# Re-planned PSUM pairs and group order for the MLA up-projections, with bank-release waits and scratch ordering in the residual and MLP stages

A Trainium2 kernel in raw Bass, reviewed for correctness before it was run.

## The reference

~~~python
import math
import jax, jax.numpy as jnp
from jax import lax
import numpy as np
D_MODEL = 2048
BATCH = 1
SEQ = 256
DEPTH = 1
CHUNK = 64
Q_BLOCK = 128
MLA_HEADS = 8
MLA_Q_LORA = 512
MLA_KV_LORA = 256
MLA_NOPE = 128
MLA_ROPE = 64
MLA_V = 128
ROPE_THETA = 10000.0
FOX_HEADS = 8
FOX_HEAD_DIM = 128
D_FF = 4 * D_MODEL
EPS = 1e-6
OFF_CQ = 0
OFF_CKV = OFF_CQ + MLA_Q_LORA
OFF_KR = OFF_CKV + MLA_KV_LORA
OFF_FQ = OFF_KR + MLA_ROPE
OFF_FK = OFF_FQ + FOX_HEADS * FOX_HEAD_DIM
OFF_FV = OFF_FK + FOX_HEADS * FOX_HEAD_DIM
OFF_FF = OFF_FV + FOX_HEADS * FOX_HEAD_DIM
OFF_G = OFF_FF + FOX_HEADS
D_IN = OFF_G + 2 * D_MODEL
kernel_name = "hybrid_mla_fox_gated_block"
def rmsnorm(x, g):
    xf = x.astype(jnp.float32)
    y = xf * lax.rsqrt(jnp.mean(xf * xf, axis=-1, keepdims=True) + EPS)
    return (y * g.astype(jnp.float32)).astype(x.dtype)
def rope_tables(seq_len):
    pos = jnp.arange(seq_len, dtype=jnp.float32)
    inv = 1.0 / (ROPE_THETA ** (jnp.arange(0, MLA_ROPE, 2, dtype=jnp.float32) / MLA_ROPE))
    ang = pos[:, None] * inv[None, :]
    return jnp.cos(ang), jnp.sin(ang)
def apply_rope(x, cos, sin):
    half = x.shape[-1] // 2
    x1, x2 = x[..., :half], x[..., half:]
    c = cos.astype(x.dtype)
    s = sin.astype(x.dtype)
    return jnp.concatenate([x1 * c - x2 * s, x1 * s + x2 * c], axis=-1)
def block_attention(q, k, v, scale, chunk_causal, cum=None):
    B, H, S, Dq = q.shape
    Dv = v.shape[-1]
    nb = S // Q_BLOCK
    qb = q.reshape(B, H, nb, Q_BLOCK, Dq).transpose(2, 0, 1, 3, 4)
    k_pos = jnp.arange(S)
    xs = (jnp.arange(nb), qb)
    if cum is not None:
        cb = cum.reshape(B, H, nb, Q_BLOCK).transpose(2, 0, 1, 3)
        xs = xs + (cb,)
    def one_block(args):
        i, q_blk = args[0], args[1]
        s = jnp.einsum('bhqd,bhkd->bhqk', q_blk, k,
                       preferred_element_type=jnp.float32) * scale
        q_pos = i * Q_BLOCK + jnp.arange(Q_BLOCK)
        if chunk_causal:
            mask = (k_pos // CHUNK)[None, :] <= (q_pos // CHUNK)[:, None]
        else:
            mask = k_pos[None, :] <= q_pos[:, None]
        if cum is not None:
            c_blk = args[2]
            s = s + c_blk[..., :, None] - cum[:, :, None, :]
        s = jnp.where(mask, s, -jnp.inf)
        p = jax.nn.softmax(s, axis=-1)
        return jnp.einsum('bhqk,bhkd->bhqd', p.astype(v.dtype), v)
    out = lax.map(one_block, xs)
    return out.transpose(1, 2, 0, 3, 4).reshape(B, H, S, Dv)
def mla_branch(proj, q_norm, w_uq, kv_norm, w_ukv, cos, sin):
    B, S, _ = proj.shape
    cq = rmsnorm(proj[..., OFF_CQ:OFF_CKV], q_norm)
    q = (cq @ w_uq).reshape(B, S, MLA_HEADS, MLA_NOPE + MLA_ROPE).transpose(0, 2, 1, 3)
    ckv = rmsnorm(proj[..., OFF_CKV:OFF_KR], kv_norm)
    kv = (ckv @ w_ukv).reshape(B, S, MLA_HEADS, MLA_NOPE + MLA_V).transpose(0, 2, 1, 3)
    k_nope, v = kv[..., :MLA_NOPE], kv[..., MLA_NOPE:]
    k_rope = apply_rope(proj[:, None, :, OFF_KR:OFF_FQ], cos, sin)
    q = jnp.concatenate([q[..., :MLA_NOPE], apply_rope(q[..., MLA_NOPE:], cos, sin)], axis=-1)
    k = jnp.concatenate(
        [k_nope, jnp.broadcast_to(k_rope, (B, MLA_HEADS, S, MLA_ROPE))], axis=-1)
    o = block_attention(q, k, v, 1.0 / math.sqrt(MLA_NOPE + MLA_ROPE), chunk_causal=True)
    return o.transpose(0, 2, 1, 3).reshape(B, S, MLA_HEADS * MLA_V)
def fox_branch(proj, f_bias):
    B, S, _ = proj.shape
    def heads(a):
        return a.reshape(B, S, FOX_HEADS, FOX_HEAD_DIM).transpose(0, 2, 1, 3)
    q = heads(proj[..., OFF_FQ:OFF_FK])
    k = heads(proj[..., OFF_FK:OFF_FV])
    v = heads(proj[..., OFF_FV:OFF_FF])
    logf = jax.nn.log_sigmoid((proj[..., OFF_FF:OFF_G] + f_bias).astype(jnp.float32))
    cum = jnp.cumsum(logf, axis=1).transpose(0, 2, 1)
    o = block_attention(q, k, v, 1.0 / math.sqrt(FOX_HEAD_DIM), chunk_causal=False, cum=cum)
    return o.transpose(0, 2, 1, 3).reshape(B, S, FOX_HEADS * FOX_HEAD_DIM)
def setup_inputs(seed: int = 0) -> dict:
    key = jax.random.key(seed)
    ks = jax.random.split(key, 20)
    f32 = jnp.float32
    def w(k, shape, fan_in):
        return jax.random.normal(k, shape, f32) * (fan_in ** -0.5)
    def gain(k, shape):
        return 1.0 + 0.02 * jax.random.normal(k, shape, f32)
    return {
        "x": jax.random.normal(ks[0], (BATCH, SEQ, D_MODEL), f32),
        "attn_norm": gain(ks[1], (DEPTH, D_MODEL)),
        "w_in": w(ks[2], (DEPTH, D_MODEL, D_IN), D_MODEL),
        "fox_f_bias": jax.random.uniform(ks[3], (DEPTH, FOX_HEADS), f32, 1.0, 6.0),
        "q_norm": gain(ks[4], (DEPTH, MLA_Q_LORA)),
        "w_uq": w(ks[5], (DEPTH, MLA_Q_LORA, MLA_HEADS * (MLA_NOPE + MLA_ROPE)), MLA_Q_LORA),
        "kv_norm": gain(ks[6], (DEPTH, MLA_KV_LORA)),
        "w_ukv": w(ks[7], (DEPTH, MLA_KV_LORA, MLA_HEADS * (MLA_NOPE + MLA_V)), MLA_KV_LORA),
        "w_mla_branch": w(ks[8], (DEPTH, MLA_HEADS * MLA_V, D_MODEL), MLA_HEADS * MLA_V),
        "w_fox_branch": w(ks[9], (DEPTH, FOX_HEADS * FOX_HEAD_DIM, D_MODEL), FOX_HEADS * FOX_HEAD_DIM),
        "w_out": w(ks[10], (DEPTH, D_MODEL, D_MODEL), D_MODEL),
        "mlp_norm": gain(ks[11], (DEPTH, D_MODEL)),
        "w_up": w(ks[12], (DEPTH, D_MODEL, D_FF), D_MODEL),
        "w_down": w(ks[13], (DEPTH, D_FF, D_MODEL), D_FF),
        "final_norm": gain(ks[14], (D_MODEL,)),
    }
def reference(x, attn_norm, w_in, fox_f_bias, q_norm, w_uq, kv_norm, w_ukv,
              w_mla_branch, w_fox_branch, w_out, mlp_norm, w_up, w_down, final_norm):
    S = x.shape[1]
    cos, sin = rope_tables(S)
    h = x
    for l in range(DEPTH):
        xn = rmsnorm(h, attn_norm[l])
        proj = xn @ w_in[l]
        y_mla = mla_branch(proj, q_norm[l], w_uq[l], kv_norm[l], w_ukv[l], cos, sin) @ w_mla_branch[l]
        y_fox = fox_branch(proj, fox_f_bias[l]) @ w_fox_branch[l]
        gates = jax.nn.sigmoid(proj[..., OFF_G:])
        g_mla, g_fox = gates[..., :D_MODEL], gates[..., D_MODEL:]
        h = h + (g_mla * y_mla + g_fox * y_fox) @ w_out[l]
        hn = rmsnorm(h, mlp_norm[l])
        u = jnp.square(jax.nn.relu(hn @ w_up[l]))
        h = h + u @ w_down[l]
    return rmsnorm(h, final_norm)
_drawn_inputs = setup_inputs
def setup_inputs(seed=0):
    import zlib
    import numpy as np
    out = dict(_drawn_inputs(seed))
    spreads = {}
    factors = {'attn_norm': 8.0, 'q_norm': 8.0, 'kv_norm': 8.0, 'mlp_norm': 9.471, 'final_norm': 7.739}
    for name, (base, spread) in spreads.items():
        noise = np.random.default_rng([zlib.crc32(name.encode()), seed]).standard_normal(out[name].shape)
        drawn = base * np.exp(spread * noise) if base else spread * noise
        out[name] = __import__('jax').numpy.asarray(drawn.astype(out[name].dtype))
    for name, factor in factors.items():
        out[name] = (out[name] * factor).astype(out[name].dtype)
    return out
~~~

## The kernel before

This version failed with a data race:

~~~text
PsumBankConflict: PSUM bank conflict (core 0): Activation READ(bank) and the earlier PE WRITE(bank) both use PSUM bank 4, partitions 0-31, and nothing orders them: the earlier instruction is PE instruction #1948 and engine Activation is only synchronized with PE instructions through #1944. Two engines may not access one 2048-byte PSUM bank within the same 32-partition quadrant at the same time, reads included and whether or not their bytes overlap (here partitions 0-127 on PE and 0-127 on Activation): the bank is one single-ported RAM per partition and the hardware does not arbitrate. On trn2 the NEFF runs to completion and NRT reports TRAINIUM_NC_ERROR_TYPE_PSUM_COLLISION (NRT_EXEC_COMPLETED_WITH_ERR, code 1004), a colliding read can return corrupted data and a colliding Activation or DVE write is mostly dropped; measured for every pairing of a PE write, an Activation read or write and a DVE read or write in one block, clean across quadrants and across banks. Order the two with a semaphore wait, or put them on different banks. (neuron-cc's scheduler fences such pairs, in a pass concourse does not run; Tile serializes the accesses to each PSUM bank.)
Prior Instruction I-3216 :  PE Matmult out=[dt.float32@bank_set+2176:[[4096, 128], [1, 256]]] in=[dt.float32@k_rope_94_set:[[512, 128], [1, 256]], dt.float32@qr_102_set+128:[[1024, 128], [1, 128]]] start_tensor_calc=False stop_tensor_calc=True tile_size=(128, 128) tile_position=(0, 0) 
[cut]
~~~

Parts that the change does not touch are left out, as marked.

~~~python
import math
from contextlib import ExitStack
import numpy as np
import concourse.bass as bass
from concourse import mybir
F32 = mybir.dt.float32
F32R = mybir.dt.float32r
ALU = mybir.AluOpType
ACT = mybir.ActivationFunctionType
AX = mybir.AxisListType
P = 128
D = 2048
T = 256
TB = T // P
CHUNK = 64
HEADS = 8
DH = 128
ROPE = 64
Q_LORA, KV_LORA = 512, 256
D_FF = 4 * D
ROPE_THETA = 10000.0
EPS = 1e-6
KT = D // P
KQ, KKV = Q_LORA // P, KV_LORA // P
OFF_CKV = Q_LORA
OFF_KR = OFF_CKV + KV_LORA
OFF_FQ = OFF_KR + ROPE
OFF_FK = OFF_FQ + HEADS * DH
OFF_FV = OFF_FK + HEADS * DH
OFF_FF = OFF_FV + HEADS * DH
OFF_G = OFF_FF + HEADS
UNIT = 1024
SLABS, COLS = 4, 256
WIDE_SLABS, WIDE = 2, 512
RING = 4
WARM_UPS = 6
MLP_PARTS = 2
FF_PART = D_FF // MLP_PARTS
FF_GROUPS = FF_PART // COLS
CHUNKS = D // WIDE
K_FF = FF_PART // P
FOX_SCALE = 1.0 / math.sqrt(DH)
MLA_SCALE = 1.0 / math.sqrt(DH + ROPE)
MASKED = -3.0e38
FF = ROPE
FEATURE, NARROW, TOKEN = "feature", "narrow", "token"
class Group:
    def __init__(self, name, g, kind, u0, units, pair):
        self.name, self.g, self.kind, self.pair = name, g, kind, pair
        self.u0, self.units, self.last = u0, units, u0 + units - 1
def make_groups():
    groups = []
    state = {"u": 0, "main": 0, "short": 0}
    def add(name, g, kind, units, pair=None, shares_unit=False):
        if pair is None:
            pair = 2 * state["main"]
            state["main"] ^= 1
        u0 = state["u"] - units if shares_unit else state["u"]
        groups.append(Group(name, g, kind, u0, units, pair))
        state["u"] = u0 + units
    def short(name, g, shares_unit=False):
        add(name, g, FEATURE, 1, 4 + 2 * state["short"], shares_unit)
        state["short"] ^= 1
    add("cq", 0, FEATURE, KT // SLABS)
    add("cq", 1, FEATURE, KT // SLABS)
    add("ckv", 0, FEATURE, KT // SLABS, 4)
    add("krff", 0, NARROW, KT // SLABS // 2, 6)
    for name in ("fq", "fk"):
        for g in range(HEADS * DH // COLS):
            add(name, g, FEATURE, KT // SLABS)
    for g in range(HEADS * DH // WIDE):
        add("fv", g, TOKEN, KT // WIDE_SLABS)
    for g in range(2 * CHUNKS):
        add("gates", g, TOKEN, KT // WIDE_SLABS)
        if g == 4:
            short("uq_nope", 0)
            short("uq_nope", 1)
        elif g == 5:
            short("uq_nope", 2)
            short("uq_nope", 3)
        elif g == 6:
            short("uq_rope", 0)
            short("uq_rope", 1)
    short("ukv_k", 0)
    short("ukv_k", 1, shares_unit=True)
    for g in range(HEADS * DH // WIDE):
        add("ukv_v", g, TOKEN, KKV // WIDE_SLABS)
    short("ukv_k", 2)
    short("ukv_k", 3, shares_unit=True)
    for name in ("y_fox", "y_mla"):
        for g in range(CHUNKS):
            add(name, g, TOKEN, HEADS // WIDE_SLABS)
    for g in range(CHUNKS):
        add("w_out", g, TOKEN, KT // WIDE_SLABS)
    for part in range(MLP_PARTS):
        for g in range(FF_GROUPS):
            add(f"up{part}", g, FEATURE, KT // SLABS)
        for g in range(CHUNKS):
            add(f"down{part}", g, TOKEN, K_FF // WIDE_SLABS)
    return groups, state["u"]
GROUPS, N_UNITS = make_groups()
BY = {(gr.name, gr.g): gr for gr in GROUPS}
def number_groups():
    n_low = n_token = n_gate = 0
    had = {}
    for gr in GROUPS:
        gr.before = had.get(gr.pair)
        had[gr.pair] = gr
        if gr.kind != TOKEN:
            gr.n, n_low = n_low, n_low + 1
        elif gr.name == "gates":
            gr.n, n_gate = n_gate, n_gate + 1
        else:
            gr.n, n_token = n_token, n_token + 1
number_groups()
TURN_M = [BY["y_mla", g + 1].u0 + 1 for g in range(3)] + [BY["w_out", 0].u0 + 2]
TURN_H = [BY["w_out", g + 1].u0 + 3 for g in range(3)] + [BY["up0", 0].u0 + 1]
def make_due():
# ... lines 119 to 121 left out
    for gr in GROUPS:
        middle = gr.u0 + gr.units // 2 - 1
        if gr.name in ("gates", "y_fox") and gr.g < 4:
            pair = gr.g if gr.name == "gates" else 4 + gr.g
            after(middle, "turned", pair)
            if gr.g < 3:
                after(middle, "scored", pair + 1)
        elif gr.name == "y_mla" and gr.g > 0:
            after(middle, "m turned", gr.g - 1)
        elif gr.name == "w_out":
            if gr.g == 0:
                after(TURN_M[3], "m turned", 3)
            else:
                after(middle, "h turned", gr.g - 1)
        elif gr.name == "up0" and gr.g == 0:
            after(middle, "h turned", 3)
        if gr.name == "cq":
            after(BY["ckv", 0].last - RING, "group", gr)
        else:
            after(gr.last - (gr.units == 1), "group", gr)
        if gr.name in ("gates", "y_fox") and gr.g < 4:
            after(gr.last, "mixed", pair)
        elif gr.name == "fv" and gr.g == 1:
            after(gr.last, "scored", 0)
        elif gr.name == "ukv_k" and gr.g == 3:
            after(gr.last, "scored", 4)
    return due
DUE = make_due()
assert all(TURN_M[g] == BY["y_mla", g + 1].u0 + 1 and TURN_H[g] == BY["w_out", g + 1].u0 + 3 for g in range(3))
C_IDENT = 0
C_MASK_FOX = C_IDENT + P
C_MASK_MLA = C_MASK_FOX + 3 * P
C_COS = C_MASK_MLA + 3 * P
C_SIN = C_COS + T
C_ONE = C_SIN + T
C_PART = C_ONE + 1
C_LEFT = C_PART + 2
C_RIGHT_M = C_LEFT + 2
C_RIGHT_N = C_RIGHT_M + HEADS
C_EPS = C_RIGHT_N + HEADS
C_COUNT = C_EPS + 1
G_ATTN = 0
G_Q = G_ATTN + KT
G_KV = G_Q + KQ
G_MLP = G_KV + KKV
G_FBIAS = G_MLP + KT
G_COUNT = G_FBIAS + 1
def constants():
# ... lines 170 to 185 left out
    for n in range(4):
        c[copy(n), C_PART + n % 2] = 1.0
        c[copy(n), C_LEFT + (0 if n >= 2 else 1)] = 1.0
        if n < 2:
            c[copy(n), C_RIGHT_M:C_RIGHT_M + HEADS] = -np.eye(HEADS)
        else:
            c[copy(n), C_RIGHT_N:C_RIGHT_N + HEADS] = np.eye(HEADS)
    c[:, C_EPS] = EPS
    return c
def program(nc, stream, x_t, x_n, consts, gains, final_gain, out_n):
    sbuf0 = (nc.sbuf_base + 511) // 512 * 512
    kib = 1024
    def at(name, offset, *shape, dt=F32):
        return nc.alloc_sbuf_tensor_at(name, [P, *shape], dt, offset=sbuf0 + offset)
    raw = at("raw", 0, RING, UNIT)
    hl = at("hl", 16 * kib, RING, 2, UNIT, dt=F32R)
    H = 48 * kib
    o_fox = at("o_fox", H, HEADS, 2, T, dt=F32R)
    resid = at("resid", H, TB, D)
    o = H + 16 * kib
    cst = at("cst", o, C_COUNT)
    gain = at("gain", o + 8 * kib, G_COUNT)
    cols = at("cols", o + 8 * kib + 512, 4, 4)
    part = at("part", o + 9 * kib, 2, 2, T)
    zsum = at("zsum", o + 13 * kib, 2, T)
    square = at("square", o + 15 * kib, WIDE)
    prob = at("prob", o + 19 * kib, 2, 3, P)
    prob_t = at("prob_t", o + 22 * kib, 2, 3, P)
    full = at("full", o + 19 * kib, 2, 2, T)
    assert C_COUNT * 4 <= 8 * kib and G_COUNT * 4 <= 512
    A = o + 25 * kib
    x_hl = at("x_hl", A, KT, 2, T, dt=F32R)
    o_mla = at("o_mla", A, HEADS, 2, T, dt=F32R)
    B = A + 32 * kib
    x_sq = at("x_sq", B, KT, T)
    qr_z = at("qr_z", B + 16 * kib, 2, 2, T)
    qr_swap = at("qr_swap", B + 20 * kib, 2, 2, T)
    fq = at("fq", B, HEADS, T)
    fk = at("fk", B + 8 * kib, HEADS, T)
    v_fox = at("v_fox", B + 16 * kib, TB, HEADS * DH)
    cq_hl = at("cq_hl", B + 24 * kib, KQ, 2, T, dt=F32R)
    qn = at("qn", B, HEADS, T)
    kn = at("kn", B + 8 * kib, HEADS, T)
    v_mla = at("v_mla", B + 16 * kib, TB, HEADS * DH)
    m_hl = at("m_hl", B, KT, 2, T, dt=F32R)
    u_hl = at("u_hl", A, K_FF, 2, T, dt=F32R)
    C = B + 32 * kib
    x_in = at("x_in", C, KT, T)
    gate = at("gate", C, 2 * CHUNKS, TB, WIDE)
    cq_z = at("cq_z", C, KQ, T)
# ... lines 236 to 249 left out
    E = C + 32 * kib
# ... lines 251 to 262 left out
    with ctx:
        sem = lambda name: ctx.enter_context(nc.semaphore(name))
        bank = ctx.enter_context(nc.psum_tensor("bank", [P, 8, 512], F32))
# ... lines 266 to 275 left out
        X_LOADED = (32, 16, 16, 16)
# ... lines 277 to 331 left out
        X_NORM, Q_NORM, KV_NORM, MLP_NORM, LAST_NORM = range(5)
        NORM_BANK = {X_NORM: 7, Q_NORM: 4, KV_NORM: 5}
# ... lines 334 to 337 left out
        FROM_X = ("cq", "ckv", "krff", "fq", "fk")
        LOW_SCALE = {"fq": FOX_SCALE, "uq_nope": MLA_SCALE, "uq_rope": MLA_SCALE}
        def slot_of(u):
            return u % RING
        def chunk(g):
            return slice(WIDE * g, WIDE * g + WIDE)
        @block.sync
        def _(sp):
# ... lines 346 to 354 left out
            for tb in range(TB):
# ... lines 356 to 358 left out
                sp.dma_start(out_n[:, tb, D // 2:], final[:, tb, D // 2:]).then_inc(stored, 16)
            sp.wait_ge(stored, 16 * 2 * TB)
        @block.gpsimd
        def _(pool):
# ... lines 363 to 371 left out
            for g in range(2):
# ... lines 373 to 377 left out
                nc.gpsimd.tensor_tensor(qr[:, 2 * g:2 * g + 2], qr_z[:, g], qr_swap[:, g],
                                        ALU.add).then_inc(query_rope_ready, 1)
            pool.wait_ge(unit_used, BY["y_fox", CHUNKS - 1].last + 1)
            pool.dma_start(resid[:], x_n).then_inc(resid_in, 16)
        @block.tensor
        def _(pe):
            def wait_for_banks(gr):
                had = gr.before
                if had is None:
                    return
                if gr.name == "uq_nope" and gr.g < 2:
                    pe.wait_ge(o_split, HEADS // 2)
                elif had.kind != TOKEN:
                    pe.wait_ge(summed, had.n + 1)
                elif had.name == "gates":
                    pe.wait_ge(gate_out, had.n + 1)
                else:
                    pe.wait_ge(token_out, had.n + 1)
            def norm_sum(norm, tiles):
                b = NORM_BANK[norm]
                if norm == X_NORM:
                    pe.wait_ge(x_squares_added, 1)
                else:
                    pe.wait_ge(q_squares_added, norm)
                for tb in range(TB):
                    for i, tile in enumerate(tiles):
                        last = nc.tensor.matmul(bank[:, b, T + tb:T + tb + 1], tile[:, tb * P:tb * P + P],
                                                cst[:, C_ONE:C_ONE + 1], start=i == 0, stop=i == len(tiles) - 1)
                last.then_inc(squares_summed, 1)
            def spread(norm):
                pe.wait_ge(rstd_col_done, norm + 1)
                for tb in range(TB):
                    last = nc.tensor.transpose(bank[:, NORM_BANK[norm], tb * P:tb * P + P],
                                               rstd_col[:, norm, tb:tb + 1].broadcast_to([P, P]),
                                               cst[:, C_IDENT:C_IDENT + P])
                last.then_inc(rstd_spread, 1)
            def high_product(ps, slot, col, x, first):
                nc.tensor.matmul(ps, hl[:, slot, 0, col:col + P], x.rearrange("p h t -> p (h t)"),
                                 start=first, stop=False)
            def low_product(ps, slot, col, x, end):
                return nc.tensor.matmul(ps[:, T:], hl[:, slot, 1, col:col + P], x[:, 0], start=False, stop=end)
            def feature_units(gr, tile, first=0, last=None, at_tile=None, before_unit=None):
                for i in range(first, gr.units if last is None else last):
# ... lines 421 to 433 left out
                    done.then_inc(unit_used, 1)
            def feature_group(gr, tile, **kw):
                wait_for_banks(gr)
                feature_units(gr, tile, **kw)
            def narrow_group(gr, tile):
                wait_for_banks(gr)
                for i in range(gr.units):
# ... lines 441 to 447 left out
                    done.then_inc(unit_used, 1)
            def key_groups(gr, other, tile):
                wait_for_banks(gr)
                wait_for_banks(other)
                u = gr.u0
                pe.wait_ge(unit_split, u + 1)
# ... lines 454 to 462 left out
            def token_units(gr, tile, first=0, last=None, before_unit=None):
                for i in range(first, gr.units if last is None else last):
# ... lines 465 to 478 left out
                    done.then_inc(unit_used, 1)
            def token_group(gr, tile, **kw):
                wait_for_banks(gr)
                token_units(gr, tile, **kw)
            def scores(i, branch):
                done = i + 4 * (branch == "mla")
                if done:
                    pe.wait_ge(max_ready, done)
                if branch == "fox":
                    pe.wait_ge(bias_ready, i + 1)
                else:
                    pe.wait_ge(key_rope_ready, 1)
                    pe.wait_ge(query_rope_ready, 1 + i // 2)
                    pe.wait_ge(summed, BY["ukv_k", i].n + 1)
                for hh in range(2):
                    h = 2 * i + hh
                    for qs, ks, c0 in ((slice(0, P), slice(0, P), 0), (slice(P, T), slice(0, T), P)):
                        dst = bank[:, 4 + hh, c0:c0 + ks.stop]
                        if branch == "fox":
                            nc.tensor.matmul(dst, fq[:, h, qs], fk[:, h, ks], start=True, stop=False)
                            last = nc.tensor.matmul(dst, left[:, qs], right[:, hh, ks], start=False, stop=True)
                        else:
                            nc.tensor.matmul(dst, qn[:, h, qs], kn[:, h, ks], start=True, stop=False)
                            last = nc.tensor.matmul(dst, qr[:, i, qs], k_rope[:, hh, ks], start=False, stop=True)
                last.then_inc(scored, 1)
            def transposes(i, branch):
                done = i + 4 * (branch == "mla")
                pe.wait_ge(prob_ready, done + 1)
                if done:
                    pe.wait_ge(o_split, done)
                for hh in range(2):
                    for piece in range(3):
                        last = nc.tensor.transpose(bank[:, 6 + hh, piece * P:piece * P + P],
                                                   prob[:, hh, piece], cst[:, C_IDENT:C_IDENT + P])
                last.then_inc(transposed, 1)
            def mix(i, branch):
                v = v_fox if branch == "fox" else v_mla
                if i == 0:
                    pe.wait_ge(token_out, BY["fv" if branch == "fox" else "ukv_v", 1].n + 1)
                pe.wait_ge(prob_t_ready, i + 4 * (branch == "mla") + 1)
                for hh in range(2):
                    cs = slice((2 * i + hh) * DH, (2 * i + hh + 1) * DH)
                    nc.tensor.matmul(bank[:, 6, hh * T:hh * T + T], v[:, 0, cs],
                                     prob_t[:, hh, 0:2].rearrange("p b q -> p (b q)"), start=True, stop=False)
                    last = nc.tensor.matmul(bank[:, 6, hh * T + P:hh * T + T], v[:, 1, cs],
                                            prob_t[:, hh, 2], start=False, stop=True)
                last.then_inc(mixed, 1)
            def attend(name, tile, branch):
                scores(0, branch)
                for i in range(4):
                    gr = BY[name, i]
                    wait_for_banks(gr)
                    token_units(gr, tile, last=gr.units // 2)
                    transposes(i, branch)
                    if i < 3:
                        scores(i + 1, branch)
                    token_units(gr, tile, first=gr.units // 2)
                    mix(i, branch)
            def turn(tile, g, pair):
                for f in range(4):
                    for tb in range(TB):
                        c0 = (f % 2) * T + tb * P
                        last = nc.tensor.transpose(bank[:, pair + f // 2, c0:c0 + P],
# ... lines 542 to 548 left out
            def turn_h(g):
                pe.wait_ge(resid_done, RESID0["w_out"] + g + 1)
                if g < 2:
                    pe.wait_ge(m_split, CHUNKS)
                else:
                    pe.wait_ge(h_split, g - 1)
# ... lines 555 to 561 left out
            def x_norm(i):
# ... lines 563 to 565 left out
                elif i == 2:
                    spread(X_NORM)
            feature_group(BY["cq", 0], x_hl, at_tile=x_ready)
            feature_group(BY["cq", 1], x_hl)
            feature_group(BY["ckv", 0], x_hl, before_unit=x_norm)
            narrow_group(BY["krff", 0], x_hl)
            feature_group(BY["fq", 0], x_hl)
            norm_sum(Q_NORM, [cq_sq[:, 0]])
            norm_sum(KV_NORM, [ckv_sq[:, 0]])
            def spread_q_kv(i):
                if i == 3:
                    spread(Q_NORM)
                    spread(KV_NORM)
            feature_group(BY["fq", 1], x_hl, before_unit=spread_q_kv)
            for g in (2, 3):
                feature_group(BY["fq", g], x_hl)
            for g in range(4):
                feature_group(BY["fk", g], x_hl)
            for g in range(2):
                token_group(BY["fv", g], x_hl)
            pe.wait_ge(scaled, BY["fk", 3].n + 1)
            attend("gates", x_hl, "fox")
            token_group(BY["gates", 4], x_hl)
            pe.wait_ge(norm_split, KQ + KKV)
            for g in (0, 1):
                feature_group(BY["uq_nope", g], cq_hl)
            token_group(BY["gates", 5], x_hl)
            for g in (2, 3):
                feature_group(BY["uq_nope", g], cq_hl)
            token_group(BY["gates", 6], x_hl)
            for g in (0, 1):
                feature_group(BY["uq_rope", g], cq_hl)
            token_group(BY["gates", 7], x_hl)
            key_groups(BY["ukv_k", 0], BY["ukv_k", 1], ckv_hl)
            for g in range(2):
                token_group(BY["ukv_v", g], ckv_hl)
            key_groups(BY["ukv_k", 2], BY["ukv_k", 3], ckv_hl)
            attend("y_fox", o_fox, "mla")
            def mla_ready(i):
                pe.wait_ge(o_split, HEADS // 2 + i + 1)
            token_group(BY["y_mla", 0], o_mla, before_unit=mla_ready)
            for g in range(1, CHUNKS):
                gr = BY["y_mla", g]
                wait_for_banks(gr)
                token_units(gr, o_mla, last=2)
                turn_m(g - 1)
                token_units(gr, o_mla, first=2)
            def m_ready(i):
                pe.wait_ge(m_split, i // 2 + 1)
            gr = BY["w_out", 0]
            wait_for_banks(gr)
            token_units(gr, m_hl, last=3, before_unit=m_ready)
            turn_m(CHUNKS - 1)
            token_units(gr, m_hl, first=3, before_unit=m_ready)
            for g in range(1, CHUNKS):
                gr = BY["w_out", g]
                wait_for_banks(gr)
# ... lines 623 to 643 left out
        def _(act):
            def unit_to_hi(u):
                slot = slot_of(u)
                act.wait_ge(unit_loaded[slot], (u // RING + 1) * 16)
                if u >= RING:
                    act.wait_ge(unit_used, u - RING + 1)
                nc.scalar.activation(hl[:, slot, 0], raw[:, slot], ACT.Copy).then_inc(unit_hi, 1)
            def low_half(gr):
                act.wait_ge(unit_used, gr.last + 1)
                if gr.n >= 2:
                    act.wait_ge(summed, gr.n - 1)
                n = 1 if gr.kind == NARROW else 2
                nc.scalar.activation(part[:, gr.n % 2, 0:n], bank[:, gr.pair:gr.pair + n, T:], ACT.Copy,
# ... lines 657 to 660 left out
            def norm_root(norm, d):
                act.wait_ge(squares_summed, norm + 1)
                root(norm, bank[:, NORM_BANK[norm], T:T + TB], d)
            def norm_his(norm, kt, src, dst, gcol):
                for k in range(kt):
                    if k % 2 == 0:
                        act.wait_ge(normed, NORMED0[norm] + k // 2 + 1)
                    nc.scalar.activation(dst[:, k, 0], src[:, k], ACT.Copy,
                                         scale=gain[:, gcol + k:gcol + k + 1]).then_inc(norm_hi, 1)
            def exps(i):
                act.wait_ge(max_ready, i + 1)
                for hh in range(2):
                    for q, piece in ((0, slice(0, 1)), (1, slice(1, 3))):
# ... lines 674 to 677 left out
            def prob_t_copy(i):
                act.wait_ge(transposed, i + 1)
                nc.scalar.activation(prob_t[:], bank[:, 6:8, 0:3 * P].rearrange("p b (k q) -> p b k q", k=3),
                                     ACT.Copy).then_inc(prob_t_ready, 1)
            def out_hi(i):
                dst = o_fox if i < 4 else o_mla
                act.wait_ge(mixed, i + 1)
                h = 2 * (i % 4)
                nc.scalar.activation(dst[:, h:h + 2, 0], bank[:, 6].rearrange("p (h t) -> p h t", h=2),
                                     ACT.Copy).then_inc(o_hi, 1)
            def gate_chunk(gr):
                act.wait_ge(unit_used, gr.last + 1)
                func = ACT.Copy if gr.g < 4 else ACT.Sigmoid
                for tb in range(TB):
                    ins = nc.scalar.activation(gate[:, gr.g, tb], bank[:, gr.pair + tb], func,
                                               scale=rstd_col[:, X_NORM, tb:tb + 1])
                ins.then_inc(gate_out, 1)
                if gr.g >= 4:
                    if gr.g == 4:
                        act.wait_ge(gate_out, 4)
                    nc.scalar.activation(gate[:, gr.g - 4], gate[:, gr.g - 4], ACT.Sigmoid).then_inc(gate_done, 1)
            def hidden_hi(gr):
                n = FULL0[gr.name] + gr.g
                act.wait_ge(full_ready, n + 1)
                nc.scalar.activation(u_hl[:, 2 * gr.g:2 * gr.g + 2, 0], full[:, gr.g % 2], ACT.Copy).then_inc(full_hi, 1)
            def square_chunk(gr, norm):
                act.wait_ge(resid_done, RESID0[gr.name] + gr.g + 1)
                for tb in range(TB):
                    ins = nc.scalar.activation(square[:], resid[:, tb, chunk(gr.g)], ACT.Square,
                                               accum_out=chunk_sq[:, norm, tb, gr.g:gr.g + 1])
                    ins.then_inc(resid_squared, 1)
            act.dma_start(gain[:], gains).then_inc(x_loaded[0], 16)
            def before(u):
                if u == BY["ckv", 0].u0 + 2:
                    act.wait_ge(consts_in, 16)
                    norm_root(X_NORM, D)
            def after(u):
                if u < RING:
                    act.wait_ge(x_loaded[u], X_LOADED[u])
                    for i in range(4 * u, 4 * u + 4):
                        nc.scalar.activation(x_hl[:, i, 0], x_in[:, i], ACT.Copy,
                                             scale=gain[:, G_ATTN + i:G_ATTN + i + 1]).then_inc(x_hi, 1)
                    if u == 3:
                        act.dma_start(cst[:], consts).then_inc(consts_in, 16)
                elif u < 2 * RING:
                    q = u - RING
                    nc.scalar.activation(x_sq[:, 4 * q:4 * q + 4], x_in[:, 4 * q:4 * q + 4],
                                         ACT.Square).then_inc(x_squared, 1)
            def take(gr):
                if gr.name == "gates":
                    gate_chunk(gr)
                elif gr.kind != TOKEN:
                    low_half(gr)
                if gr.name == "ckv":
                    act.wait_ge(scaled, gr.n + 1)
                    nc.scalar.activation(cq_sq[:], cq_z[:], ACT.Square).then_inc(qkv_squared, 1)
                    nc.scalar.activation(ckv_sq[:], ckv_z[:], ACT.Square).then_inc(qkv_squared, 1)
                elif gr.name == "fq" and gr.g == 0:
                    norm_root(Q_NORM, Q_LORA)
# ... lines 737 to 741 left out
                elif gr.name == "fk" and gr.g == 0:
                    act.wait_ge(ff_abs, 1)
                    nc.scalar.activation(ff_c[FF:], ff_b[FF:], ACT.Exp, scale=-1.0).then_inc(ff_exp, 1)
                    act.wait_ge(ff_exp, 1)
                    nc.scalar.activation(ff_b[FF:], ff_c[FF:], ACT.Ln,
                                         bias=cst[FF:, C_ONE:C_ONE + 1]).then_inc(ff_ln, 1)
# ... lines 748 to 753 left out
            def m_to_hi(g):
                act.wait_ge(m_turned, g + 1)
                pair = 4 + 2 * (g % 2)
                nc.scalar.activation(m_hl[:, 4 * g:4 * g + 4, 0],
                                     bank[:, pair:pair + 2].rearrange("p b (f t) -> p (b f) t", f=2),
                                     ACT.Copy).then_inc(m_hi, 1)
            def h_to_hi(g):
                act.wait_ge(h_turned, g + 1)
                pair = 4 + 2 * (g % 2)
                for f in range(4):
                    k = 4 * g + f
                    nc.scalar.activation(hn_hl[:, k, 0], bank[:, pair + f // 2, (f % 2) * T:(f % 2) * T + T], ACT.Copy,
                                         scale=gain[:, G_MLP + k:G_MLP + k + 1]).then_inc(h_hi, 1)
            for u in range(N_UNITS):
                before(u)
                unit_to_hi(u)
                after(u)
                for what, g in DUE[u]:
# ... lines 772 to 781 left out
                    else:
                        h_to_hi(g)
            act.wait_ge(last_summed, 1)
            root(LAST_NORM, mean_col[:, 1], D)
            act.wait_ge(gained, CHUNKS // 2)
            act.wait_ge(rstd_col_done, LAST_NORM + 1)
            for tb in range(TB):
                nc.scalar.activation(final[:, tb, :D // 2], final[:, tb, :D // 2], ACT.Copy,
                                     scale=rstd_col[:, LAST_NORM, tb:tb + 1]).then_inc(final_left, 1)
        @block.vector
        def _(dve):
            steps = [0]
            def then_wait(ins):
                steps[0] += 1
                ins.then_inc(vec_step, 1)
                dve.wait_ge(vec_step, steps[0])
            def unit_to_lo(u):
# ... lines 799 to 879 left out
            def bias_factor(i):
# ... lines 881 to 883 left out
                for hh in range(2):
                    h = 2 * i + hh
                    ins = nc.vector.tensor_scalar(right[f, hh], ff_c[f], cst[f, C_RIGHT_M + h:C_RIGHT_M + h + 1],
                                                  cst[f, C_RIGHT_N + h:C_RIGHT_N + h + 1], ALU.mult, ALU.add)
                ins.then_inc(bias_ready, 1)
            def maxima(i):
                dve.wait_ge(scored, i + 1)
# ... lines 891 to 900 left out
            def normalize(i):
                dve.wait_ge(exp_done, 4 * (i + 1))
                then_wait(nc.vector.reciprocal(cols[:, 3], cols[:, 2]))
                for hh in range(2):
                    for q, piece in ((0, slice(0, 1)), (1, slice(1, 3))):
                        c = 2 * q + hh
                        ins = nc.vector.tensor_scalar(prob[:, hh, piece], prob[:, hh, piece],
                                                      cols[:, 3, c:c + 1], None, ALU.mult)
                ins.then_inc(prob_ready, 1)
            def out_lo(i):
                dst = o_fox if i < 4 else o_mla
# ... lines 912 to 927 left out
            def square_rms():
                dve.wait_ge(resid_squared, TB * CHUNKS)
                then_wait(nc.vector.tensor_reduce(mean_col[:, 0], chunk_sq[:, 0], AX.X, ALU.add))
                then_wait(nc.vector.tensor_scalar(mean_col[:, 0], mean_col[:, 0], 1.0 / D, EPS, ALU.mult, ALU.add))
                nc.vector.reciprocal(rstd_col[:, MLP_NORM], mean_col[:, 0]).then_inc(rstd_col_done, 1)
                dve.wait_ge(rstd_col_done, MLP_NORM + 1)
            def take_tokens(gr):
                dve.wait_ge(unit_used, gr.last + 1)
                both, c = bank[:, gr.pair:gr.pair + 2], chunk(gr.g)
                if gr.name == "fv":
                    for tb in range(TB):
                        ins = nc.vector.tensor_scalar(v_fox[:, tb, c], bank[:, gr.pair + tb],
                                                      rstd_col[:, X_NORM, tb:tb + 1], None, ALU.mult)
                    ins.then_inc(token_out, 1)
                elif gr.name == "ukv_v":
                    if gr.g == 0:
                        dve.wait_ge(query_rope_ready, 2)
                    nc.vector.tensor_copy(v_mla[:, :, c], both).then_inc(token_out, 1)
                elif gr.name == "y_fox":
                    dve.wait_ge(gate_done, gr.g + 1)
                    nc.vector.tensor_tensor(gate[:, CHUNKS + gr.g], gate[:, CHUNKS + gr.g], both,
                                            ALU.mult).then_inc(token_out, 1)
                elif gr.name == "y_mla":
                    nc.vector.tensor_tensor(gate[:, gr.g], gate[:, gr.g], both, ALU.mult).then_inc(token_out, 1)
                    dve.wait_ge(token_out, gr.n + 1)
                    nc.vector.tensor_tensor(gate[:, gr.g], gate[:, gr.g], gate[:, CHUNKS + gr.g],
                                            ALU.add).then_inc(merged, 1)
                elif gr.name == "w_out":
                    if gr.g == 0:
                        dve.wait_ge(resid_in, 16)
                    nc.vector.tensor_tensor(resid[:, :, c], resid[:, :, c], both, ALU.add).then_inc(resid_done, 1)
                    dve.wait_ge(resid_done, RESID0[gr.name] + gr.g + 1)
                else:
                    for tb in range(TB):
                        ins = nc.vector.scalar_tensor_tensor(resid[:, tb, c], bank[:, gr.pair + tb],
                                                             rstd_col[:, MLP_NORM, tb:tb + 1], resid[:, tb, c],
                                                             ALU.mult, ALU.add)
                    ins.then_inc(resid_done, 1)
                    if gr.name == "down1" and gr.g < CHUNKS // 2:
                        if gr.g == 0:
                            dve.wait_ge(gain_rows_in, 16)
                        dve.wait_ge(resid_done, RESID0[gr.name] + gr.g + 1)
                        nc.vector.tensor_tensor(final[:, :, c], resid[:, :, c],
                                                gain_rows[:, c].unsqueeze(1).broadcast_to([P, TB, WIDE]),
                                                ALU.mult).then_inc(gained, 1)
            def m_to_lo(g):
                pair = 4 + 2 * (g % 2)
                dve.wait_ge(m_hi, g + 1)
                nc.vector.tensor_tensor(m_hl[:, 4 * g:4 * g + 4, 1],
                                        bank[:, pair:pair + 2].rearrange("p b (f t) -> p (b f) t", f=2),
                                        m_hl[:, 4 * g:4 * g + 4, 0].bitcast(F32), ALU.subtract).then_inc(m_split, 1)
            def h_to_lo(g):
                pair = 4 + 2 * (g % 2)
                for f in range(4):
                    k = 4 * g + f
                    dve.wait_ge(h_hi, k + 1)
                    ins = nc.vector.scalar_tensor_tensor(
                        hn_hl[:, k, 1], bank[:, pair + f // 2, (f % 2) * T:(f % 2) * T + T],
                        gain[:, G_MLP + k:G_MLP + k + 1], hn_hl[:, k, 0].bitcast(F32), ALU.mult, ALU.subtract)
                ins.then_inc(h_split, 1)
            def before(u):
                if u == BY["ckv", 0].u0 + 2:
                    reciprocal_rms(X_NORM)
            def after(u):
                if u < RING:
                    for i in range(4 * u, 4 * u + 4):
                        dve.wait_ge(x_hi, i + 1)
                        nc.vector.scalar_tensor_tensor(
                            x_hl[:, i, 1], x_in[:, i], gain[:, G_ATTN + i:G_ATTN + i + 1],
                            x_hl[:, i, 0].bitcast(F32), ALU.mult, ALU.subtract).then_inc(x_split, 1)
                elif u == 6:
                    dve.wait_ge(x_squared, 2)
# ... lines 1000 to 1039 left out
            for u in range(N_UNITS):
# ... lines 1041 to 1043 left out
                for what, g in DUE[u]:
# ... lines 1045 to 1053 left out
                    elif what == "h turned":
                        h_to_lo(g)
            dve.wait_ge(resid_squared, 2 * TB * CHUNKS)
            nc.vector.tensor_reduce(mean_col[:, 1], chunk_sq[:, 1], AX.X, ALU.add).then_inc(last_summed, 1)
            reciprocal_rms(LAST_NORM)
# ... lines 1059 to 1088 left out
def kernel(x, attn_norm, w_in, fox_f_bias, q_norm, w_uq, kv_norm, w_ukv,
# ... lines 1090 to 1106 left out
    aps = [nc.dram_tensor(k, v.shape, F32, kind="ExternalInput").ap() for k, v in arrays.items()]
    out_n = nc.dram_tensor("out_n", (P, TB, D), F32, kind="ExternalOutput").ap()
# ... lines 1109 to 1113 left out
~~~

## The change

The MLA query and key/value up-projection groups are reordered between the gate groups and given explicit PSUM pairs, so that banks 4-5 are free when the MLA scores start and banks 6-7 are released before the probability transposes. The bank-release wait of the tensor engine now follows the semaphore that `w_out` and the `down` groups really increment, `resid_done`. The squaring scratch gets one row per token block with a wait before reuse. The low half of the normalised hidden state is computed only after the scalar engine has left the bank.

~~~diff
--- before.py
+++ after.py
@@ -49,19 +49,18 @@
         self.name, self.g, self.kind, self.pair = name, g, kind, pair
         self.u0, self.units, self.last = u0, units, u0 + units - 1
 def make_groups():
     groups = []
-    state = {"u": 0, "main": 0, "short": 0}
+    state = {"u": 0, "main": 0}
     def add(name, g, kind, units, pair=None, shares_unit=False):
         if pair is None:
             pair = 2 * state["main"]
             state["main"] ^= 1
         u0 = state["u"] - units if shares_unit else state["u"]
         groups.append(Group(name, g, kind, u0, units, pair))
         state["u"] = u0 + units
-    def short(name, g, shares_unit=False):
-        add(name, g, FEATURE, 1, 4 + 2 * state["short"], shares_unit)
-        state["short"] ^= 1
+    def short(name, g, pair, shares_unit=False):
+        add(name, g, FEATURE, 1, pair, shares_unit)
     add("cq", 0, FEATURE, KT // SLABS)
     add("cq", 1, FEATURE, KT // SLABS)
     add("ckv", 0, FEATURE, KT // SLABS, 4)
     add("krff", 0, NARROW, KT // SLABS // 2, 6)
@@ -69,25 +68,25 @@
         for g in range(HEADS * DH // COLS):
             add(name, g, FEATURE, KT // SLABS)
     for g in range(HEADS * DH // WIDE):
         add("fv", g, TOKEN, KT // WIDE_SLABS)
-    for g in range(2 * CHUNKS):
+    for g in range(CHUNKS):
         add("gates", g, TOKEN, KT // WIDE_SLABS)
-        if g == 4:
-            short("uq_nope", 0)
-            short("uq_nope", 1)
-        elif g == 5:
-            short("uq_nope", 2)
-            short("uq_nope", 3)
-        elif g == 6:
-            short("uq_rope", 0)
-            short("uq_rope", 1)
-    short("ukv_k", 0)
-    short("ukv_k", 1, shares_unit=True)
-    for g in range(HEADS * DH // WIDE):
-        add("ukv_v", g, TOKEN, KKV // WIDE_SLABS)
-    short("ukv_k", 2)
-    short("ukv_k", 3, shares_unit=True)
+    this, other = 2 * state["main"], 2 - 2 * state["main"]
+    add("gates", 4, TOKEN, KT // WIDE_SLABS, this)
+    for g, pair in enumerate((4, 6, other, 4)):
+        short("uq_nope", g, pair)
+    add("gates", 5, TOKEN, KT // WIDE_SLABS, this)
+    short("uq_rope", 0, 6)
+    short("ukv_k", 0, 4)
+    short("ukv_k", 1, other, shares_unit=True)
+    add("gates", 6, TOKEN, KT // WIDE_SLABS, this)
+    short("uq_rope", 1, 4)
+    short("ukv_k", 2, 6)
+    short("ukv_k", 3, other, shares_unit=True)
+    add("gates", 7, TOKEN, KT // WIDE_SLABS, this)
+    add("ukv_v", 0, TOKEN, KKV // WIDE_SLABS, other)
+    add("ukv_v", 1, TOKEN, KKV // WIDE_SLABS, 6)
     for name in ("y_fox", "y_mla"):
         for g in range(CHUNKS):
             add(name, g, TOKEN, HEADS // WIDE_SLABS)
     for g in range(CHUNKS):
@@ -142,9 +141,9 @@
         if gr.name in ("gates", "y_fox") and gr.g < 4:
             after(gr.last, "mixed", pair)
         elif gr.name == "fv" and gr.g == 1:
             after(gr.last, "scored", 0)
-        elif gr.name == "ukv_k" and gr.g == 3:
+        elif gr.name == "ukv_v" and gr.g == 1:
             after(gr.last, "scored", 4)
     return due
 DUE = make_due()
 assert all(TURN_M[g] == BY["y_mla", g + 1].u0 + 1 and TURN_H[g] == BY["w_out", g + 1].u0 + 3 for g in range(3))
@@ -207,9 +206,9 @@
     gain = at("gain", o + 8 * kib, G_COUNT)
     cols = at("cols", o + 8 * kib + 512, 4, 4)
     part = at("part", o + 9 * kib, 2, 2, T)
     zsum = at("zsum", o + 13 * kib, 2, T)
-    square = at("square", o + 15 * kib, WIDE)
+    square = at("square", o + 15 * kib, TB, WIDE)
     prob = at("prob", o + 19 * kib, 2, 3, P)
     prob_t = at("prob_t", o + 22 * kib, 2, 3, P)
     full = at("full", o + 19 * kib, 2, 2, T)
     assert C_COUNT * 4 <= 8 * kib and G_COUNT * 4 <= 512
@@ -390,8 +389,10 @@
                 elif had.kind != TOKEN:
                     pe.wait_ge(summed, had.n + 1)
                 elif had.name == "gates":
                     pe.wait_ge(gate_out, had.n + 1)
+                elif had.name in RESID0:
+                    pe.wait_ge(resid_done, RESID0[had.name] + had.g + 1)
                 else:
                     pe.wait_ge(token_out, had.n + 1)
             def norm_sum(norm, tiles):
                 b = NORM_BANK[norm]
@@ -503,8 +504,10 @@
                 last.then_inc(scored, 1)
             def transposes(i, branch):
                 done = i + 4 * (branch == "mla")
                 pe.wait_ge(prob_ready, done + 1)
+                if branch == "mla" and i == 0:
+                    pe.wait_ge(token_out, BY["ukv_v", 1].n + 1)
                 if done:
                     pe.wait_ge(o_split, done)
                 for hh in range(2):
                     for piece in range(3):
@@ -512,10 +515,10 @@
                                                    prob[:, hh, piece], cst[:, C_IDENT:C_IDENT + P])
                 last.then_inc(transposed, 1)
             def mix(i, branch):
                 v = v_fox if branch == "fox" else v_mla
-                if i == 0:
-                    pe.wait_ge(token_out, BY["fv" if branch == "fox" else "ukv_v", 1].n + 1)
+                if branch == "fox" and i == 0:
+                    pe.wait_ge(token_out, BY["fv", 1].n + 1)
                 pe.wait_ge(prob_t_ready, i + 4 * (branch == "mla") + 1)
                 for hh in range(2):
                     cs = slice((2 * i + hh) * DH, (2 * i + hh + 1) * DH)
                     nc.tensor.matmul(bank[:, 6, hh * T:hh * T + T], v[:, 0, cs],
@@ -586,21 +589,17 @@
             pe.wait_ge(scaled, BY["fk", 3].n + 1)
             attend("gates", x_hl, "fox")
             token_group(BY["gates", 4], x_hl)
             pe.wait_ge(norm_split, KQ + KKV)
-            for g in (0, 1):
+            for g in range(HEADS * DH // COLS):
                 feature_group(BY["uq_nope", g], cq_hl)
-            token_group(BY["gates", 5], x_hl)
-            for g in (2, 3):
-                feature_group(BY["uq_nope", g], cq_hl)
-            token_group(BY["gates", 6], x_hl)
-            for g in (0, 1):
+            for g in range(2):
+                token_group(BY["gates", 5 + g], x_hl)
                 feature_group(BY["uq_rope", g], cq_hl)
+                key_groups(BY["ukv_k", 2 * g], BY["ukv_k", 2 * g + 1], ckv_hl)
             token_group(BY["gates", 7], x_hl)
-            key_groups(BY["ukv_k", 0], BY["ukv_k", 1], ckv_hl)
             for g in range(2):
                 token_group(BY["ukv_v", g], ckv_hl)
-            key_groups(BY["ukv_k", 2], BY["ukv_k", 3], ckv_hl)
             attend("y_fox", o_fox, "mla")
             def mla_ready(i):
                 pe.wait_ge(o_split, HEADS // 2 + i + 1)
             token_group(BY["y_mla", 0], o_mla, before_unit=mla_ready)
@@ -701,10 +700,12 @@
                 act.wait_ge(full_ready, n + 1)
                 nc.scalar.activation(u_hl[:, 2 * gr.g:2 * gr.g + 2, 0], full[:, gr.g % 2], ACT.Copy).then_inc(full_hi, 1)
             def square_chunk(gr, norm):
                 act.wait_ge(resid_done, RESID0[gr.name] + gr.g + 1)
+                if norm or gr.g:
+                    act.wait_ge(resid_squared, TB * (norm * CHUNKS + gr.g))
                 for tb in range(TB):
-                    ins = nc.scalar.activation(square[:], resid[:, tb, chunk(gr.g)], ACT.Square,
+                    ins = nc.scalar.activation(square[:, tb], resid[:, tb, chunk(gr.g)], ACT.Square,
                                                accum_out=chunk_sq[:, norm, tb, gr.g:gr.g + 1])
                     ins.then_inc(resid_squared, 1)
             act.dma_start(gain[:], gains).then_inc(x_loaded[0], 16)
             def before(u):
@@ -979,9 +980,10 @@
             def h_to_lo(g):
                 pair = 4 + 2 * (g % 2)
                 for f in range(4):
                     k = 4 * g + f
-                    dve.wait_ge(h_hi, k + 1)
+                    if f % 2 == 0:
+                        dve.wait_ge(h_hi, k + 2)
                     ins = nc.vector.scalar_tensor_tensor(
                         hn_hl[:, k, 1], bank[:, pair + f // 2, (f % 2) * T:(f % 2) * T + T],
                         gain[:, G_MLP + k:G_MLP + k + 1], hn_hl[:, k, 0].bitcast(F32), ALU.mult, ALU.subtract)
                 ins.then_inc(h_split, 1)
~~~

## The check

The check is the build for the chip, then a run in the instruction-level simulator with its race detector on. The run must end, and the outputs must be finite and agree with the reference within bounds. The ways it can end:

A. it passes
B. a data race: two accesses to the same memory (SBUF, PSUM or DRAM) that nothing orders, a PSUM bank conflict among them
C. a semaphore race: a wait that different increments can meet, or an increment or clear that is not ordered with a wait and can change what the wait sees
D. deadlock or hang: instructions wait on each other for ever, whether the build finds the cycle, the simulator stops, or the run times out
E. NaN or inf turns up in an output or on the way
F. wrong values: finite, but they differ from the reference by more than the check allows
G. a read of memory that was never written or still holds another tile's data, or an access out of bounds
H. the build refuses the kernel: no space, an operand or instruction that the hardware rules do not allow, or a check of the builder such as low-precision accumulation
I. the chip stops the program with an error

## The review, before the run

**The reported conflict.** Formerly `ukv_k` 2 used pair 4, and `scores(0, "mla")` waited only for `ukv_k` 0. PE could therefore write bank 4 while the scalar engine was still in `low_half`.

Sixteen groups take alternating pairs before `this, other`, so `main` is 0, `this` is 0 and `other` is 2. The new owners are:
- Pair 4: `uq_nope` 0, `uq_nope` 3, `ukv_k` 0, `uq_rope` 1, then the scores.
- Pair 6: `uq_nope` 1, `uq_rope` 0, `ukv_k` 2, `ukv_v` 1, then the transposes.
- Pair 2: `gates` 3, `uq_nope` 2, `ukv_k` 1, `ukv_k` 3, `ukv_v` 0, `y_fox` 1.
- Pair 0: `gates` 4-7, then `y_fox` 0.

The first scores have no explicit wait for `uq_rope` 1. However, `ukv_v` 0 waits `summed` for `ukv_k` 3, whose `n` is two higher, and `summed` counts in group order. That closes banks 4-5.

Banks 6-7 are closed by `pe.wait_ge(token_out, BY["ukv_v", 1].n + 1)` in `transposes`. The same wait covers the `v_mla` read in `mix`. `uq_nope` 0 and 1 keep the `o_split` wait of 4. `uq_nope` 2 follows `gates` 3 and takes the `gate_out` branch.

**Deadlock, with unit numbers.** Let `gates` 4 start at a. The short groups take units a+8 to a+11, a+20, a+21, a+30 and a+31. `ukv_v` takes a+40 and a+41, and `y_fox` 0 starts at a+42. The body of `after` is hidden; the `RING` slack implies work falls due four units later.
- `uq_nope` 3 (unit a+11) needs `uq_nope` 0 summed. That is due at iteration a+11 and needs only unit a+8 used.
- `y_fox` 0 needs `gates` 7 out, due at a+43.
- The MLA exps fall due at a+45, before `transposes(0)` needs `prob_ready` 5.
- `ukv_v` 1 is due at a+44, before its new wait.

No cycle was found.

**Old token wait.** `token_out` reaches only 2+2+4+4 = 12, while a wait on `w_out` 0 would ask for 13. The new `resid_done` branch corrects this. It needs `"down0"` in `RESID0`, which is defined out of sight. The shown keys are `w_out` and, through `gr.name`, `down1`. Since `down0` also increments `resid_done`, the `down1` base must already count it.

That branch also orders `down0` residual writes before `down1` reads: DVE `resid_done`, PE in `up1`, `unit_used`, DVE.

**Squaring scratch.** `square` is now 4 KiB at o+15k, ending where `prob` starts at o+19k; zsum ends at o+15k. The wait `TB * (norm * CHUNKS + gr.g)` equals all earlier increments, two per chunk, so it is reachable and exact.

**`h_to_lo`.** Waiting for `k + 2` at even `f` means both scalar reads of that bank are over. The count reaches 4g+4, so the wait ends. `m_to_lo` already waits for one activation covering both banks.

**Reused SBUF.** `v_mla` overlays `qr_z` and `qr_swap`; `query_rope_ready` at 2 guards it. `qn` and `kn` overlay `fq` and `fk`, whose last reads precede on PE. `m_hl` overlays all of these, but its first write follows `m_turned`, after the last MLA mix. `resid` overlays `o_fox`; its load waits for the last `y_fox` unit.

**Turns.** `w_out` 0 at unit index 6 needs `m_split` 4, due at u0+6, which needs only three units used. `turn_h(3)` after two `up0` units needs `w_out` 3, due at u0+3. Both are reachable.

**Numerics.** Arithmetic is unchanged. `rstd` squared after relu-square is algebraically right. Q, K and probabilities stay fp32, which the steep logits need.

**Least trust.** The stages after the first MLA scores: the earlier run stopped there, and much of the up/down and final code (buffer overlays, `final`, `RESID0`, weight packing) is not shown. Weight packing must follow `GROUPS` order. Every suspicion in the visible code is closed by a wait.

Chances: A 0.57, B 0.18, C 0.03, D 0.07, E 0.02, F 0.07, G 0.03, H 0.02, I 0.01.

Forecast: A.

## The result

The version passed the check. It also gave the right result on a Trainium2 chip.

## Why

**The reported conflict.** The message names PE matmul #1948, writing `bank_set+2176` from `k_rope` and `qr`. Offset 2176 is 4·512+128, which is bank 4 at column 128. In `scores(0, "mla")` that is the fourth matmul: `hh` 0, second query block, rope half.

Activation was ordered only through #1944, the instruction just before those four. In the old plan `key_groups` for `ukv_k` 2 and 3 stood immediately before the scores, and `ukv_k` 2 owned pair 4. The scores waited on `summed` for `ukv_k` 0 only. The reader is therefore most likely `low_half` of `ukv_k` 2, although the printed message does not name it.

**Banks 4-5 now.** The last group on pair 4 is `uq_rope` 1. `ukv_v` 0 takes pair 2 after `ukv_k` 3, so `pe.wait_ge(summed, had.n + 1)` runs on PE before the scores. `ukv_k` 3 is numbered two after `uq_rope` 1, so a `summed` that rises in group order covers both. Putting either `ukv_v` group on pair 4 would have left the vector engine's evacuation unordered with the scores.

**Banks 6-7 now.** `ukv_v` 1 owns pair 6 and is read by `take_tokens`. The transposes write banks 6 and 7 after `pe.wait_ge(token_out, BY["ukv_v", 1].n + 1)`. The old wait stood in `mix`, after the transposes. It guarded `v_mla`, and under the new pairs it would stand after the first writes to these banks. Whether `prob_ready` alone would have been enough was not run.

**Parity.** Sixteen groups take alternating pairs before `this, other`, so `this` is 0 and `other` is 2. The explicit pairs leave `main` at 0. `y_fox` 0 then follows `gates` 7 on pair 0, and `y_fox` 1 follows `ukv_v` 0 on pair 2.

**A wait that could not be met.** `token_out` rises 2+2+4+4 = 12 times, over `fv`, `ukv_v`, `y_fox` and `y_mla`. `w_out` 0 has `n` 12, so its successor on the pair, `w_out` 2, would have asked for 13. `w_out` and `down` increment `resid_done` instead, and the new branch waits on that. The old version stopped at the bank conflict, so this hang was not run.

**A second bank conflict.** In `h_to_lo`, `f` 0 and 1 share a bank. With the wait at `k + 1`, the vector engine could read that bank for `f` 0 while the scalar engine read it for `f` 1. The Trainium skill, page "PSUM — Partial Sum Buffer", says that two engines reading one bank and quadrant together also collide. The wait for `k + 2` at even `f` ends both scalar reads first. This conflict was not run either.

**Scratch.** `square` now holds 2·512 floats, 4 KiB, from o+15k to the start of `prob` at o+19k exactly. `TB * (norm * CHUNKS + gr.g)` equals all increments made before that chunk. One chunk more in the count would have made the scalar engine wait for itself.

**Not settled.** No run leaves out one edit at a time, so the need for each is read from the code. Whether the old single-row `square` would have been reported is unknown. The exact increments of `summed` and the bases in `RESID0` are not shown; only the pass as a whole supports them.

## On a chip

The Trainium skill, page "PSUM — Partial Sum Buffer", says that has_written bits persist from earlier kernels and are all set in a fresh process. The attention matmuls open their groups with `start=True`, and `high_product` takes `start=first`. The version also gave the right result on a Trainium2 chip, which settles that run but not every timing of the engines.

## The review in hindsight

The forecast was right. The deciding step was the table of owners per pair, together with the remark that "`ukv_v` 0 waits `summed` for `ukv_k` 3, whose `n` is two higher". It showed that banks 4-5 were released although the first scores carry no wait for `uq_rope` 1.

The count of `token_out` against 13 showed that the old wait could not be met, and the count behind `square_chunk` showed that the added wait can be. The place named for least trust, the stages after the first MLA scores, was well chosen. The old run had never reached them, and two of the edits there remove faults that it could not have shown.

One small gap: the overlay check of `v_mla` names `qr_z` and `qr_swap`, but not `v_fox`, which lies at the same offset `B + 16 * kib`. That reuse is safe, because PE issues the last Fox `mix` before the `ukv_v` groups, and `take_tokens` waits on `unit_used`.

## What to carry to other kernels

When a group order or a bank plan changes, list the owners of each PSUM bank pair in issue order, and name the semaphore that ends each owner's last read before the next write. Check that each release wait uses a semaphore which that owner, or work ordered after its last read, really increments, and that the count can be reached. A run that stops at its first race says nothing of later stages, so look there for the same kinds of fault, two engines reading one bank included.
